# A change to a kernel

A Trainium2 kernel in raw Bass for eight cores. Each change is traced through the code before it is run; then its result is given, and at the end why.

## The inputs

From the reference program:

~~~python
D_MODEL = 1024
BATCH = 8
SEQ = 2048
DEPTH = 1
DEC_BATCH = 128
DEC_SEQ = 4
PAST_LEN = 16384
PAGE_SIZE = 128
N_META = 16
POOL_WIDTH = D_MODEL // 2
POOL_WINDOWS = (2, 4, 8, 16)
POOL_GROUPS = len(POOL_WINDOWS)
POOL_GROUP_DIM = POOL_WIDTH // POOL_GROUPS
POOL_BUF = max(POOL_WINDOWS) - 1
GLA_HEADS = 4
GLA_WIDTH = D_MODEL // 2
GLA_DV = GLA_WIDTH // GLA_HEADS
GLA_DK = GLA_DV // 2
GLA_KW = GLA_HEADS * GLA_DK
GLA_GATE_RANK = 16
GLA_TAU = 16.0
GLA_CHUNK = 64
D_FF = -(-8 * D_MODEL // (3 * 256)) * 256
EPS = 1e-6
_IN_SIZES = (POOL_WIDTH, GLA_KW, GLA_KW, GLA_WIDTH, GLA_WIDTH, GLA_GATE_RANK, D_MODEL, D_MODEL)
IN_DIM = sum(_IN_SIZES)
IN_SPLIT_IDX = tuple(int(s) for s in np.cumsum(_IN_SIZES)[:-1])
kernel_name = 'hybrid_pool_gla_gated_decoder_step'
def setup_inputs(seed: int = 0) -> dict:
    key = jax.random.key(seed)
    ks = jax.random.split(key, 20)
    f32 = jnp.float32
    nrm = lambda k, s, sc: jax.random.normal(k, s, f32) * sc
    return {
        'x_prompt': nrm(ks[0], (BATCH, SEQ, D_MODEL), 1.0),
        'x_sample': nrm(ks[1], (DEC_BATCH, DEC_SEQ, D_MODEL), 1.0),
        'state_pool': nrm(ks[2], (DEPTH, DEC_BATCH, POOL_BUF, POOL_WIDTH), 1.0),
        'state_gla': nrm(ks[3], (DEPTH, DEC_BATCH, GLA_HEADS, GLA_DK, GLA_DV), 1.0),
        'meta_tokens': nrm(ks[4], (N_META, D_MODEL), 1.0),
        'g_mix': 1.0 + nrm(ks[5], (DEPTH, D_MODEL), 0.05),
        'w_in': nrm(ks[6], (DEPTH, D_MODEL, IN_DIM), D_MODEL ** -0.5),
        'w_gk_up': nrm(ks[7], (DEPTH, GLA_GATE_RANK, GLA_KW), GLA_GATE_RANK ** -0.5),
        'b_gk': nrm(ks[8], (DEPTH, GLA_KW), 0.01),
        'w_pool_group': nrm(ks[9], (DEPTH, POOL_GROUPS, POOL_GROUP_DIM, POOL_GROUP_DIM), POOL_GROUP_DIM ** -0.5),
        'pool_scale': 1.0 + nrm(ks[10], (DEPTH, POOL_WIDTH), 0.1),
        'w_pool_proj': nrm(ks[11], (DEPTH, POOL_WIDTH, D_MODEL), POOL_WIDTH ** -0.5),
        'g_gla_norm': 1.0 + nrm(ks[12], (DEPTH, GLA_DV), 0.05),
        'w_gla_proj': nrm(ks[13], (DEPTH, GLA_WIDTH, D_MODEL), GLA_WIDTH ** -0.5),
        'w_out': nrm(ks[14], (DEPTH, D_MODEL, D_MODEL), D_MODEL ** -0.5),
        'g_ffn': 1.0 + nrm(ks[15], (DEPTH, D_MODEL), 0.05),
        'w_ffn_in': nrm(ks[16], (DEPTH, D_MODEL, 2 * D_FF), D_MODEL ** -0.5),
        'w_ffn_out': nrm(ks[17], (DEPTH, D_FF, D_MODEL), D_FF ** -0.5),
        'g_final': 1.0 + nrm(ks[18], (D_MODEL,), 0.05),
    }
~~~

## The kernel

This version passes the check below. Parts that the changes do not touch are left out, as marked.

~~~python
import numpy as np
from contextlib import ExitStack
import concourse.bass as bass
import concourse.mybir as mybir
from concourse.bass_utils import run_bass_kernel_spmd
F32 = mybir.dt.float32
BF16 = mybir.dt.bfloat16
AF = mybir.ActivationFunctionType
ALU = mybir.AluOpType
AX = mybir.AxisListType
D = 1024
NH = 4
DK = 64
DV = 128
DFF = 2816
EPS = 1e-6
SR = 80
NS = 64
PT = 1024
MC = PT + SR
SC = PT
MG = PT + NS
FF_GROUPS = [(0, 6), (6, 8), (14, 8)]
NRING = 4
NX = 3
C_ID = 0
C_MA = 128
C_MAS = 256
C_SEG = 336
C_D0 = 354
C_D0S = 866
C_GN = 946
C_GK = 1074
C_BG = 1202
C_PS = 1204
C_NB = 1208
NCS = 1210
BLK = {'S': (SC, SR), 'T': (SC, NS), 'A': (0, 512), 'B': (512, 512), 'X': (0, 364), 'Y': (364, 364), 'Z': (728, 360)}
UNITS = {0: ['S', 0, 1, 2, 3, 4, 5, 6, 7], 1: [0, 1, 2, 3, 4, 5, 6, 7]}
COLS = {0: ['X', 'Y', 'Z'], 1: ['A', 'B']}
def ucol(u):
    return (SC, SR, 8) if u == 'S' else (u * 128, 128, u)
def mcol(u):
    return (SC, NS, 8) if u == 'S' else (u * 128, 128, u)
def units_in(p, blk):
    c0, n = BLK[blk]
    return [u for u in UNITS[p] if mcol(u)[0] < c0 + n and mcol(u)[0] + mcol(u)[1] > c0]
def blocks_of(p, u):
    return [b for b in COLS[p] if u in units_in(p, b)]
# ... lines 50 to 58 left out
    same = (seg[:, None] == seg[None, :]) & (seg[:, None] >= 0)
# ... lines 60 to 70 left out
def slab_list():
    out = []
    for p in range(2):
        first = [('a', 0), ('a', 3), ('a', 2), ('a', 1), ('ssb', 0), ('a', 5)] if p == 0 else [('a', 3), ('a', 0), ('a', 2), ('a', 1)]
        out += [(p, k, x) for k, x in first + [('a', j) for j in (4, 6, 7, 8, 9, 10, 11)]]
        out += [(p, k, x) for k, x in [('f', 0), ('f', 1), ('f', 2), ('g', 0), ('g', 1)] + [('f', j) for j in range(3, 15)]]
    return out
SLABS = slab_list()
def plan():
# ... lines 80 to 83 left out
    def send():
        while ring['sent'] < min(len(SLABS), ring['limit']):
            j = ring['sent']
            if j >= NRING and j - NRING not in ring['done']:
                break
            add(('slab', j))
            ring['sent'] += 1
    def take(p, kind, x):
        send()
        j = ring['next']
        ring['next'] += 1
        assert SLABS[j] == (p, kind, x) and j < ring['sent'], (SLABS[j], p, kind, x)
        return j
    def drop(j):
        ring['done'].add(j)
        send()
    def stage(freed):
        sg['i'] ^= 1
        before, sg['held'][sg['i']] = sg['held'][sg['i']], freed
        return sg['i'], before
    def put(step):
        add(step)
        if step[0] == 'sB' and step[2] == 'S':
            drop(step[3])
    def spread(dense, side, t0, t1):
        acc, k = 0.0, 0
        for cost in dense:
            acc += cost
            want = max(0, min(len(side), int(len(side) * (acc - t0) / (t1 - t0))))
            while k < want:
                put(side[k])
                k += 1
        while k < len(side):
            put(side[k])
            k += 1
    def gk(p, blk, ci):
        s0 = stage(('scan', p, blk, 0))
        s1 = stage(('scan', p, blk, 1))
        add(('gk', p, blk, ci, s0, s1))
    late_gate = []
    def flush():
        while late_gate:
            add(late_gate.pop(0))
# ... lines 127 to 147 left out
    for p in range(2):
        has_s = p == 0
        units, cols = UNITS[p], COLS[p]
        if has_s:
# ... lines 152 to 232 left out
            jo = take(0, 'a', 2)
            for k, u in enumerate(units):
                add(('og', p, u, jo, stage(('G2', p, u))))
                if k == 0:
                    add(('win', 0, 'B', 2))
        else:
# ... lines 239 to 262 left out
            add(('pbp',))
            jo = take(1, 'a', 2)
            for u in units:
                add(('og', p, u, jo, stage(('G2', p, u))))
        drop(jo)
        jq = take(p, 'a', 1)
        if has_s:
            jss = take(0, 'ssb', 0)
            jp = take(0, 'a', 5)
            for j in range(4):
                add(('qk', 0, 'S', j, jq))
        for j in range(4):
            add(('qk', p, 'A', j, jq))
        add(('rot', 6))
        side = [('sA', p, units[0])]
        nU = len(units)
        for t in range(nU + 2):
            if t + 1 < nU:
                side.append(('sA', p, units[t + 1]))
            if p and 1 <= t <= nU:
                side.append(('sC', p, units[t - 1]))
            if t < nU:
                side.append(('sB', p, units[t]))
                if units[t] == 'S':
                    side[-1] += (jss,)
            if not p and 1 <= t <= nU:
                side.append(('sC', p, units[t - 1]))
            if 1 <= t <= nU:
                side.append(('sD', p, units[t - 1]))
            if t < nU:
                side.append(('sR', p, units[t]))
        held = {}
        def dense():
            if has_s:
                ring['limit'] = ring['sent']
            for j in range(4):
                add(('qk', p, 'B', j, jq))
                yield 1.73
                if has_s:
                    for half in range(2):
                        add(('wp', j, half, jp))
                    yield 0.44
            drop(jq)
            if has_s:
                drop(jp)
            j0 = take(p, 'a', 4)
            if has_s:
                for i, cost in enumerate(gate(p, 'a', 0, j0, None, cols[:1])):
                    if i < 5:
                        add(('winl', i))
                    yield cost
                flush()
                yield from gate(p, 'a', 0, j0, None, cols[1:])
            else:
                yield from gate(p, 'a', 0, j0, None, cols)
            drop(j0)
            j1 = take(p, 'a', 6)
# ... lines 320 to 326 left out
            else:
                yield from gate(p, 'b', 0, held['b0'], held['w'], cols[:1])
                yield from gate(p, 'b', 1, held['b1'], held['w'], cols[:1])
        spread(dense(), side, 2.0, 58.0 if has_s else 61.0)
        add(('rot', 8))
        ring['limit'] = len(SLABS)
# ... lines 333 to 365 left out
        add(('n2t', p, order[-1]))
        side, late = [], []
        if has_s:
            side += [('pf', k) for k in range(NX)]
            for k in range(8):
                side += [('pfs', k), ('pfa', k)]
            side.insert(12, ('smp', 4))
            late.append(('smq', 0))
        else:
            add(('gsp',))
        ticks = {'n': 0}
        def tick():
            ticks['n'] += 1
            if late and ticks['n'] % 2 == 0:
                add(late.pop(0))
            if ticks['n'] % 4 == 0 and side:
                s = side.pop(0)
                add(s)
                if s[0] == 'smp':
                    late.append(('smq', s[1]))
        fslab = 0
        for gi, (f0, nf) in enumerate(FF_GROUPS):
            last = gi == len(FF_GROUPS) - 1
            subs = []
            def ffn(blk, sub, n, js):
                for j in range(n):
                    key = (p, gi, sub + j, blk)
                    s = stage(('act',) + key)
                    if len(js) == 2:
                        add(('fg', key, js[0], j * 128, s))
                        add(('fu', key, js[1], j * 128, s[0]))
                    else:
                        add(('fg', key, js[0], j * 128, s))
                        add(('fu', key, js[0], 256 + j * 128, s[0]))
                    tick()
# ... lines 401 to 447 left out
            for u in order:
                if u == 'S':
                    add(('dS', gi, j0, j1))
                    add(('fs', p, u))
                    add(('ff', p, wait.pop(0)))
                    wait.append(u)
                    continue
                add(('dn', (p, gi, 0, u, 0), 512, j0))
# ... lines 456 to 476 left out
                if wait:
                    add(('ff', p, wait.pop(0)))
                wait.append(u)
            if p == 1:
                add(('fw', order[-1]))
# ... lines 482 to 487 left out
class Events:
    def __init__(self, nc, es, known):
        self.nc, self.es, self.known = nc, es, known
        self.sems, self.n, self.told = {}, {}, {}
    def up(self, sem, *key, by=1):
        if sem not in self.sems:
            self.sems[sem] = self.es.enter_context(self.nc.semaphore(sem))
            self.n[sem] = 0
        self.n[sem] += by
        self.told[key] = (sem, self.n[sem])
        return self.sems[sem], by
    def at(self, *key):
        sem, n = self.known.get(key, ('none', 1)) if self.known is not None else ('none', 1)
        if self.known and sem == 'none':
            raise KeyError(key)
        if sem not in self.sems:
            self.sems[sem] = self.es.enter_context(self.nc.semaphore(sem))
            self.n[sem] = 0
        return self.sems[sem], n
def build_program():
    counted, _ = emit(None)
    return emit(counted)[1]
def emit(known):
# ... lines 511 to 513 left out
    up, at = ev.up, ev.at
    def din(name, shape):
        return nc.dram_tensor(name, list(shape), F32, kind="ExternalInput").ap()
    def dout(name, shape):
        return nc.dram_tensor(name, list(shape), F32, kind="ExternalOutput").ap()
# ... lines 519 to 537 left out
    def sb(name, shape, dt=F32):
        return es.enter_context(nc.sbuf_tensor(name, list(shape), dt))
# ... lines 540 to 550 left out
    ident_b = sb("ident_b", [128, 128], BF16)
# ... lines 552 to 561 left out
    ofb = [sb(f"ofb{i}", [128, 512], BF16) for i in range(3)]
# ... lines 563 to 570 left out
    banks = [es.enter_context(nc.psum_tensor(f"ps{i}", [128, 512], F32)) for i in range(8)]
    def f32v(r, off, n):
        return r[:, off // 2:off // 2 + 2 * n].bitcast(F32)
    def bfv(r, off, n):
        return r[:, off // 2:off // 2 + n]
# ... lines 576 to 593 left out
    ofT = bfv(R4, 8960, 4 * MG).rearrange("p (h n) -> p h n", h=4)
# ... lines 595 to 605 left out
    def w8(j):
        return ring[j % NRING][:, :].rearrange("p (k n) -> p k n", k=8)
    def w4(j):
        return ring[j % NRING][:, :].rearrange("p (k n) -> p k n", k=4)
    def prep_bufs(blk):
        return [x.rearrange("p (c n) -> p c n", c=2) for x in {'S': prepS, 'A': prepA, 'B': prepB}[blk]]
    def cum_of(ci, n):
        return cumb[ci][:, 0:2 * n].rearrange("p (c n) -> p c n", c=2)
    def v_of(u):
        return vS if u == 'S' else vTM[:, u, :]
    def dec_of(p, u):
        return decS[:, :, 16:17] if u == 'S' else dec[p][:, :, u:u + 1]
    def dec_before(p, u):
        return dec_of(0, 7) if (p, u) == (1, 0) else dec_of(p, 'S' if u == 0 else u - 1)
    def unit_before(p, u, n=1):
        i = UNITS[p].index(u) - n
        return (p, UNITS[p][i]) if i >= 0 else ((0, UNITS[0][i]) if p else None)
# ... lines 623 to 625 left out
    def tensor_engine(e):
        held = [None] * 8
        rot = {'n': 8, 'i': 0}
        seen = set()
        def bank(key, freed, b=None):
            if b is None:
                rot['i'] = (rot['i'] + 1) % rot['n']
                b = rot['i']
            if held[b] is not None:
                e.wait_ge(*at(*held[b]))
            held[b] = freed
            bank_of[key] = b
            return banks[b]
        def slab(j, key):
            slab_last[j] = key
            if j not in seen:
                seen.add(j)
                if j > 0:
                    e.wait_ge(*at('slab', j))
        def once(*key):
            if key not in seen:
                seen.add(key)
                return True
            return False
        def feature(key, freed, wk, src, blk, K=8):
            c0, n = BLK[blk]
            out = bank(key, freed)[:, 0:n]
            for k in range(K):
                ins = e.matmul(out, lhsT=wk(k), rhs=src[:, k, c0:c0 + n], start=(k == 0), stop=(k == K - 1))
            return ins
        def token(key, freed, rk, src, u, K=8, n=512):
            c0, r, us = ucol(u) if key[0] == 'v' else mcol(u)
            out = bank(key, freed)[0:r, 0:n]
            for k in range(K):
                ins = e.matmul(out, lhsT=src[:, k, c0:c0 + r], rhs=rk(k), start=(k == 0), stop=(k == K - 1))
            return ins
        def sample(key, freed, r0, r1, src, K, n=512):
            out = bank(key, freed)
            for k in range(K):
                for hf, rk in enumerate((r0, r1)):
                    ins = e.matmul(out[64 * hf:64 * hf + 64, 0:n], lhsT=src[:, k, SC:SC + NS], rhs=rk(k),
                                   start=(k == 0), stop=(k == K - 1))
            return ins
        for s in steps:
# ... lines 670 to 757 left out
            elif what == 'qk':
                p, blk, c, j = s[1:]
                slab(j, ('qk', p, blk, c))
                ins = feature(('qk', p, blk, c), ('qkE', p, blk, c), lambda k: w8(j)[:, k, c * 128:(c + 1) * 128], hT,
                              'T' if blk == 'S' and c < 2 else blk)
                ins.then_inc(*up('qk_mm', 'qk', p, blk, c))
            elif what == 'rot':
                rot['n'] = s[1]
                rot['i'] %= s[1]
            elif what == 'wp':
                g, half, j = s[1:]
                slab(j, ('wp', g, half))
                e.wait_ge(*at('wps'))
                ins = e.matmul(bank(('wp', g, half), ('wpE', g, half))[:, :], lhsT=wg_s[:, g, :],
                               rhs=w4(j)[:, g, half * 512:(half + 1) * 512], start=True, stop=True)
                ins.then_inc(*up('pool_w', 'wp', g, half))
            elif what == 'sA':
# ... lines 775 to 777 left out
                if once('qkE', p, blk):
                    for c in range(4):
                        e.wait_ge(*at('qkE', p, blk, c))
                out = bank(('sc', p, u), ('am', p, u))
                n = mcol(u)[1]
                psv = out[0:n, :].rearrange("p (h n) -> p h n", h=4)
                for c in range(2):
# ... lines 785 to 787 left out
                if u in ('S', 0, 1):
                    pt = bank(('kT', p, u), ('kE', p, u))[:].bitcast(BF16)
                    for c in range(2):
                        ins = e.transpose(out=pt[0:r, c * 128:(c + 1) * 128], in_=keT[:, c, c0:c0 + r], identity=ident_b[:, :])
                    ins.then_inc(*up('k_tr', 'kT', p, u))
            elif what == 'sB':
                p, u = s[1:3]
                c0, r, us = ucol(u)
                i = UNITS[p].index(u)
                kl = kdm[0][0:SR, 0, :] if u == 'S' else keTM[:, u, :]
                if u == 'S':
# ... lines 799 to 804 left out
                e.wait_ge(*at('vE', p, u))
                out = bank(('kv', p, u), ('Sf', p, u))
                for c in range(2) if u != 'S' else ():
                    ins = e.matmul(out[:, c * 256:(c + 1) * 256], lhsT=kl[:, c * 128:(c + 1) * 128],
# ... lines 809 to 814 left out
                if u != 'S':
                    e.wait_ge(*at('Sb', *unit_before(p, u)))
                    bo = bank(('o', p, u), ('ob', p, u), 6 + i % 2)
                    sbo = Sb[(i + 1 - p) % 2]
                    for h in range(4):
                        hv = slice(h * 128, (h + 1) * 128)
                        e.matmul(bo[:, hv], lhsT=attm[i % 2][:, h, :], rhs=vTM[:, us, hv], start=True, stop=False)
                        ins = e.matmul(bo[:, hv], lhsT=qeZ[:, h, c0:c0 + 128], rhs=sbo[:, h // 2, :], start=False, stop=True)
                    ins.then_inc(*up('out_mm', 'o', p, u))
                else:
                    j = s[3]
                    slab(j, ('o', 0, 'S'))
                    sv = ring[j % NRING][:, :].rearrange("p (s c v) -> p s c v", s=16, c=2)
                    p1 = bank(('o', 0, 'S'), ('oTs',))
                    for h in range(4):
                        e.matmul(p1[:, h * NS:(h + 1) * NS], lhsT=vS[0:NS, h * 128:(h + 1) * 128],
                                 rhs=attm[0][0:NS, h, 0:NS], start=(h == 0), stop=False, skip_group_check=True)
                    for s_ in range(16):
                        for c in range(2):
                            o = p1[:, 2 * c * NS:(2 * c + 2) * NS].rearrange("p (e n) -> p e n", e=2)[:, :, 4 * s_:4 + 4 * s_]
                            ins = e.matmul(o, lhsT=sv[:, s_, c, :], rhs=qeZ[:, 2 * c:2 * c + 2, SC + 4 * s_:SC + 4 + 4 * s_],
                                           start=False, stop=(s_ == 15 and c == 1), skip_group_check=True)
                    ins.then_inc(*up('out_mm', 'o', 0, 'S'))
            elif what == 'sR':
                p, u = s[1:]
                if u == 'S':
                    e.wait_ge(*at('oTs'))
                    bo = bank(('oS',), ('ob', 0, 'S'), 6)
                    for h in (0, 2, 1, 3):
                        ins = e.matmul(bo[64 * (h // 2):64 * (h // 2) + 64, (h % 2) * 128:(h % 2 + 1) * 128],
                                       lhsT=sqb[:, h * NS:(h + 1) * NS], rhs=cs[:, C_ID:C_ID + 128], start=True, stop=True)
                    ins.then_inc(*up('out_mm', 'oS'))
            elif what == 'g1':
                key, j = s[1:3]
                p, kind, half, blk, c = key
                slab(j, ('g1',) + key)
                ins = feature(('g1',) + key, ('tanh',) + key, lambda k: w8(j)[:, k, c * 128:(c + 1) * 128], hT, blk)
                ins.then_inc(*up('gate_mm', 'g1', *key))
            elif what == 'g2':
                key, j = s[1:3]
                p, kind, half, blk, c = key
                oc = half * 4 + c
                if kind == 'a':
                    if once('wpE'):
                        e.wait_ge(*at('wpE', 3, 1))
                    for b in {'X': ['A'], 'Y': ['A', 'B'], 'Z': ['B', 'T'], 'A': ['A'], 'B': ['B']}[blk]:
                        if once('pooled', p, b):
                            e.wait_ge(*at('pooled', p, b, 3))
                else:
                    slab(j, ('g2',) + key)
                    for u in units_in(p, blk):
                        if once('ofT', p, u):
                            e.wait_ge(*at('ofT', p, u))
                            if u == 'S':
                                e.wait_ge(*at('ofTS'))
                ins = feature(('g2',) + key, ('mg' if kind == 'a' else 'mgb',) + key,
                              lambda k: (wprime if kind == 'a' else w4(j))[:, k, oc * 128:(oc + 1) * 128],
                              pooled if kind == 'a' else ofT, blk, K=4)
                ins.then_inc(*up('branch_mm', 'g2', *key))
            elif what == 'o':
                p, u, half, j = s[1:]
                slab(j, ('op', p, u, half))
                for blk in blocks_of(p, u):
                    if once('merged', p, blk):
                        e.wait_ge(*at('mg', p, 'b', 0, blk, 3))
                        e.wait_ge(*at('mg', p, 'b', 1, blk, 3))
                ins = token(('op', p, u, half), ('x2', p, u, half), lambda k: w8(j)[:, k, :], merged, u)
                ins.then_inc(*up('outproj_mm', 'op', p, u, half))
            elif what == 'oS':
                j0, j1 = s[1:]
                slab(j0, ('op', 0, 'S'))
                slab(j1, ('op', 0, 'S'))
                ins = sample(('op', 0, 'S'), ('x2', 0, 'S'), lambda k: w8(j0)[:, k, :], lambda k: w8(j1)[:, k, :], merged, 8)
                ins.then_inc(*up('outproj_mm', 'op', 0, 'S'))
            elif what in ('fg', 'fu'):
                key, j, w0, _ = s[1:]
                p, gi, f, blk = key
                slab(j, (what,) + key)
                if what == 'fg' and once('n2t', p, blk):
                    for u in units_in(p, blk):
                        e.wait_ge(*at('n2t', p, u))
                        if u == 'S':
# ... lines 897 to 921 left out
            elif what == 'smp':
                for c in (s[1], s[1] + 1):
                    e.wait_ge(*at('smk', c))
                    out = bank(('smp', c), ('smpA', c))
                    for s2 in range(2):
                        for h in range(4):
# ... lines 928 to 931 left out
    def scalar_engine(e):
        def ps(*key):
            return banks[bank_of[key]]
        def square(dst, src, r, us, *key):
            e.activation(out=dst[0:r, :], in_=src, func=AF.Square, scale=1.0 / 32.0,
                         accum_out=stat[0:r, us * 8:us * 8 + 1]).then_inc(*up('sumsq', 'sq', *key))
        sq_last = {'key': None}
        for s in steps:
            what = s[0]
            if what == 'setup':
                e.wait_ge(*at('negh'))
                e.activation(out=stat[0:1, 7:8], in_=negh[0:1, 0:1], func=AF.Square, scale=1.0, bias=0.0)
                e.wait_ge(*at('gmb'))
                e.activation(out=gmix_bc[:, 512:1024], in_=ps('gmb', 1)[:, :], func=AF.Copy).then_inc(*up('gain_hi', 'gmixhi'))
            elif what == 'n1s':
                i = s[1]
                u = UNITS[0][i]
                c0, r, us = ucol(u)
                e.wait_ge(*at('x', 0, u))
# ... lines 951 to 953 left out
            elif what == 'nT':
                i = s[1]
                u = UNITS[0][i]
                c0, r, us = ucol(u)
                e.wait_ge(*at('nT', i))
                bb = ps('nT', i)[:].bitcast(BF16)
                e.activation(out=hT[:, :, c0:c0 + r], in_=bb.rearrange("p (c n) -> p c n", c=8)[:, :, 0:r],
                             func=AF.Copy).then_inc(*up('norm_out', 'hT', 0, u))
            elif what == 'u':
                p, blk, g = s[1:4]
                e.wait_ge(*at('u', p, blk, g))
                if blk == 'S':
                    e.activation(out=Eb[:, g, 15:31], in_=ps('u', p, blk, g)[:, NS:SR], func=AF.Copy).then_inc(*up('u_out', 'uM', g))
                    if g == 0:
                        e.wait_ge(*at('d_hist'))
                    e.activation(out=xe[g][:, :, 15:19], in_=ps('u', p, blk, g)[:, 0:NS].rearrange("p (s t) -> p s t", s=16),
                                 func=AF.Copy).then_inc(*up('u_out', 'uE', p, blk, g))
                    continue
                e0 = 31 if blk == 'A' else 543
                if p == 1 and blk == 'A':
                    if g == 0:
                        e.wait_ge(*at('n1a', 1, 7))
                        e.wait_ge(*at('exps', 1, 'A'))
                    e.activation(out=Eb[:, g, 16:31], in_=Ehist[:, g, :], func=AF.Copy).then_inc(*up('u_out', 'uH', g))
                e.activation(out=Eb[:, g, e0:e0 + 512], in_=ps('u', p, blk, g)[:, 0:512],
                             func=AF.Copy).then_inc(*up('u_out', 'uE', p, blk, g))
                if blk == 'B':
                    e.wait_ge(*at('uE', p, blk, g))
                    if p == 1:
                        e.wait_ge(*at('uH', g))
                    e.activation(out=Ehist[:, g, :], in_=Eb[:, g, 1040:1055], func=AF.Copy).then_inc(*up('u_out', 'uT', p, g))
            elif what == 'v':
                p, u = s[1:3]
                if p == 1:
                    us = ucol(u)[2]
                    e.wait_ge(*at('v', p, u))
                    e.activation(out=vTM[:, us, :], in_=ps('v', p, u)[:, :], func=AF.Copy).then_inc(*up('v_out_act', 'vE', p, u))
            elif what == 'zr':
                p, blk = s[1:]
# ... lines 993 to 995 left out
                if before:
                    e.wait_ge(*at('gk', *before))
                e.activation(out=zrT[:, 0:n], in_=ps('zr', p, blk)[:, 0:n], func=AF.Copy).then_inc(*up('rank_out', 'zrE', p, blk))
            elif what == 'gk':
                p, blk, ci, *sg = s[1:]
# ... lines 1001 to 1004 left out
                for c in range(2):
                    if sg[c][1]:
                        e.wait_ge(*at(*sg[c][1]))
                    e.activation(out=sgt[sg[c][0]][:, 0:n], in_=ps('gk', p, blk, c)[:, 0:n], func=AF.Exp, scale=-1.0,
                                 bias=cs[:, C_NB + c:C_NB + c + 1]).then_inc(*up('decay_exp', 'gexp', p, blk, c))
                for c in range(2):
                    e.wait_ge(*at('gexp', p, blk, c))
                    e.activation(out=sgt[sg[c][0]][:, 0:n], in_=sgt[sg[c][0]][:, 0:n], func=AF.Ln, scale=1.0,
                                 bias=1.0).then_inc(*up('decay_ln', 'gln', p, blk, c))
            elif what == 'exps':
# ... lines 1015 to 1020 left out
                if (p, blk) == (1, 'A'):
                    e.wait_ge(*at('stored', 6))
                    e.wait_ge(*at('stored', 7))
                e.activation(out=eT, in_=cum_of(ci, n), func=AF.Exp, scale=-1.0 / 16.0).then_inc(*up('decay_e', 'eT', p, blk))
                e.activation(out=eiT, in_=cum_of(ci, n), func=AF.Exp, scale=1.0 / 16.0).then_inc(*up('decay_e', 'exps', p, blk))
            elif what == 'og':
                p, u, j, (si, before) = s[1:]
# ... lines 1028 to 1030 left out
                n = 256 if u == 'S' else 512
                e.activation(out=sgt[si][:, 0:n], in_=ps('og', p, u)[:, 0:n], func=AF.Silu).then_inc(*up('og_out', 'ogE', p, u))
            elif what == 'wp':
                g, half, j = s[1:]
                e.wait_ge(*at('wp', g, half))
                e.activation(out=wprime[:, g, half * 512:(half + 1) * 512], in_=ps('wp', g, half)[:, :],
                             func=AF.Copy).then_inc(*up('pool_wo', 'wpE', g, half))
            elif what == 'sA':
                p, u = s[1:]
                if u in ('S', 0, 1):
                    r = ucol(u)[1]
                    e.wait_ge(*at('kT', p, u))
                    kt = keS if u == 'S' else keTM[:, u, :]
                    e.activation(out=kt[0:r, :], in_=ps('kT', p, u)[:].bitcast(BF16)[0:r, 0:256],
                                 func=AF.Copy).then_inc(*up('k_out', 'kE', p, u))
            elif what == 'sB':
                p, u = s[1:3]
                i = UNITS[p].index(u)
                e.wait_ge(*at('Sf', p, u))
                old = unit_before(p, u, 2)
                if old and old != (0, 'S'):
                    e.wait_ge(*at('o', *unit_before(p, u)))
                for c in range(2):
                    e.activation(out=Sb[(i + p) % 2][:, c, :], in_=Sf[:, c, :], func=AF.Copy,
                                 scale=dec_of(p, u)[:, c, :]).then_inc(*up('state_b', 'Sb', p, u))
                if u == 'S':
                    e.wait_ge(*at('o', 0, 'S'))
                    e.wait_ge(*at('swin', 3))
                    e.activation(out=sqb[:, 0:4 * NS], in_=ps('o', 0, 'S')[:, 0:4 * NS], func=AF.Copy).then_inc(*up('sample_o', 'oTs'))
            elif what == 'sR':
                p, u = s[1:]
                n = 256 if u == 'S' else 512
                before = unit_before(p, u)
                e.wait_ge(*(at('oS') if u == 'S' else at('o', p, u)))
                if before:
                    e.wait_ge(*at('red', *before))
                src = ps('oS') if u == 'S' else ps('o', p, u)
                e.activation(out=sqb[:, 0:n], in_=src[:, 0:n], func=AF.Square, scale=DV ** -0.5).then_inc(*up('head_sq', 'hsq', p, u))
            elif what == 'g1':
                key, j, (si, before) = s[1:]
                n = BLK[key[3]][1]
                e.wait_ge(*at('g1', *key))
                if before:
                    e.wait_ge(*at(*before))
                e.activation(out=sgt[si][:, 0:n], in_=ps('g1', *key)[:, 0:n], func=AF.Tanh, scale=0.5).then_inc(*up('gate_out', 'tanh', *key))
            elif what == 'n2s':
                p, u = s[1:]
                if u == 'S':
                    e.wait_ge(*at('x2', 0, 'S'))
                    square(hbS, xS, 128, 8, 'n2', 0, 'S')
                else:
                    e.wait_ge(*at('x2', p, u, 1))
                    square(hb1[u], xres[:, u, :], 128, u, 'n2', p, u)
            elif what == 'smq':
                for c in (s[1], s[1] + 1):
                    e.wait_ge(*at('smpA', c))
                    for s2 in range(2):
                        for c2 in range(2):
                            x = Sall[:, c * 512 + (s2 * 2 + c2) * 128:c * 512 + (s2 * 2 + c2 + 1) * 128]
                            e.activation(out=x, in_=x, func=AF.Copy,
                                         scale=decS[:, c2, 2 * c + s2:2 * c + s2 + 1]).then_inc(*up('sample_st', 'smpD', c))
            elif what == 'gsp':
                e.wait_ge(*at('red', 1, 7))
                for c in range(2):
                    e.activation(out=sqb[:, c * 128:(c + 1) * 128], in_=Sf[:, c, :], func=AF.Copy,
                                 scale=dec_of(1, 7)[:, c, :]).then_inc(*up('state_last', 'gspE'))
            elif what == 'pfs':
# ... lines 1098 to 1100 left out
            elif what == 'fg':
# ... lines 1102 to 1104 left out
                if before:
                    e.wait_ge(*at(*before))
                e.activation(out=sgt[si][:, 0:n], in_=ps('fg', *key)[:, 0:n], func=AF.Silu).then_inc(*up('silu', 'silu', *key))
            elif what == 'fs':
                p, u = s[1:]
# ... lines 1110 to 1121 left out
            elif what == 'fq':
# ... lines 1123 to 1126 left out
                e.wait_ge(*at(*key))
                e.activation(out=junk[:, c0:c0 + n], in_=xres[:, 7, c0:c0 + n], func=AF.Square, scale=1.0 / 32.0,
                             accum_out=gst[:, 8 * k:8 * k + 1]).then_inc(*up('sumsq', 'fq', k))
            elif what == 'fw':
                yb = xg[:, 640:1024]
                e.wait_ge(*at('last_r'))
                e.wait_ge(*at('xg', 2))
                e.activation(out=yb, in_=yb, func=AF.Copy, scale=stat[:, 16:17]).then_inc(*up('last_y', 'yb'))
    def vector_engine(e):
        def ps(*key):
            return banks[bank_of[key]]
        def sums(p, blk, g, wt, freed):
# ... lines 1139 to 1141 left out
            E = Eb[:, g, e0:e0 + n]
# ... lines 1143 to 1146 left out
            e.tensor_tensor(out=wt[0][:, 0:ln], in0=E[:, 1:n], in1=E[:, 0:ln], op=ALU.add).then_inc(*up('sums', 'sum', p, blk, g, 0))
# ... lines 1148 to 1164 left out
        def scaled(x, dst, g_bc, r, us, *key):
            e.wait_ge(*at('rstd', *key))
            return e.scalar_tensor_tensor(out=dst[0:r, :], in0=x, scalar=stat[0:r, us * 8 + 2:us * 8 + 3], in1=g_bc[0:r, :],
                                          op0=ALU.mult, op1=ALU.mult)
# ... lines 1169 to 1172 left out
        for s in steps:
            what = s[0]
            if what == 'setup':
                e.memset(zrT[0:64, 0:128], 1.0).then_inc(*up('init', 'ones'))
                e.memset(qeZ[:, :, :], 0.0).then_inc(*up('init', 'qz'))
                e.wait_ge(*at('d_id'))
                e.tensor_copy(out=ident_b[:, :], in_=cs[:, C_ID:C_ID + 128]).then_inc(*up('init', 'ident'))
                e.wait_ge(*at('gmb'))
                e.tensor_copy(out=gmix_bc[:, 0:512], in_=ps('gmb', 0)[:, :]).then_inc(*up('init', 'gmixlo'))
# ... lines 1182 to 1218 left out
            elif what == 'decs':
# ... lines 1220 to 1222 left out
                if blk == 'S':
                    e.tensor_copy(out=decS[:, :, 0:16], in_=eT[:, :, 3:NS:4]).then_inc(*up('decay_k', 'decS0'))
                    e.tensor_copy(out=decS[:, :, 16:17], in_=eT[:, :, SR - 1:SR]).then_inc(*up('decay_k', 'dec', 0, 'S'))
                else:
                    k0 = 0 if blk == 'A' else 4
                    e.tensor_copy(out=dec[p][:, :, k0:k0 + 4], in_=eT[:, :, 127:512:128]).then_inc(*up('decay_k', 'dec', p, blk))
            elif what == 'og' and s[1] == 1:
                p, u, j, (si, before) = s[1:]
                e.wait_ge(*at('ogE', p, u))
# ... lines 1232 to 1234 left out
            elif what == 'qk':
# ... lines 1236 to 1239 left out
                pq = ps('qk', p, blk, j)
                if blk == 'S' and j < 2:
                    n = NS
                if j == 0:
                    e.wait_ge(*at('exps', p, blk))
# ... lines 1245 to 1247 left out
                if j < 2:
                    for h in range(2):
                        pr = slice(h * 64, h * 64 + 64)
                        e.scalar_tensor_tensor(out=qeZ[pr, 2 * c + h, c0:c0 + n], in0=pq[pr, 0:n], scalar=DK ** -0.5, in1=eT[pr, c, 0:n],
                                               op0=ALU.mult, op1=ALU.mult).then_inc(*up('qk_out', 'qkE', p, blk, j))
                else:
# ... lines 1254 to 1257 left out
            elif what == 'sA':
                p, u = s[1:]
                c0, r, us = mcol(u)
                i = UNITS[p].index(u)
                mk = cs[0:r, C_MAS:C_MAS + NS] if u == 'S' else cs[0:r, C_MA:C_MA + 128]
                e.wait_ge(*at('sc', p, u))
                if i >= 2:
                    e.wait_ge(*at('o', p, UNITS[p][i - 2]))
                e.tensor_tensor(out=attm[i % 2][0:r, :, 0:r], in0=ps('sc', p, u)[0:r, :].rearrange("p (h n) -> p h n", h=4)[:, :, 0:r],
                                in1=mk.unsqueeze(1).to_broadcast([r, 4, r]), op=ALU.mult).then_inc(*up('att', 'am', p, u))
            elif what == 'sB':
# ... lines 1269 to 1277 left out
                else:
                    e.wait_ge(*at('Sb', *unit_before(p, u)))
                    e.wait_ge(*at('Sf', *unit_before(p, u)))
                    if (p, u) == (1, 0):
                        e.wait_ge(*at('dec', 1, 'A'))
                        e.wait_ge(*at('dec', 1, 'B'))
                    for c in range(2):
                        for h in range(2):
                            pr = slice(h * 64, h * 64 + 64)
                            e.scalar_tensor_tensor(out=Sf[pr, c, :], in0=Sf[pr, c, :], scalar=dec_before(p, u)[pr, c, :],
                                                   in1=pk[pr, c * 256 + h * 128:c * 256 + (h + 1) * 128],
                                                   op0=ALU.mult, op1=ALU.add).then_inc(*up('state', 'Sf', p, u))
            elif what == 'sR':
                p, u = s[1:]
                nh = 2 if u == 'S' else 4
                i = UNITS[p].index(u)
                col = gst[:, (i % 2) * 8:(i % 2) * 8 + nh]
                e.wait_ge(*at('hsq', p, u))
                if unit_before(p, u, 2):
                    e.wait_ge(*at('ob', *unit_before(p, u, 2)))
                e.tensor_reduce(out=col, in_=sqb[:, 0:128 * nh].rearrange("p (h v) -> p h v", h=nh), op=ALU.add,
                                axis=AX.X).then_inc(*up('head_sum', 'red', p, u))
            elif what == 'sC':
                p, u = s[1:]
                us = ucol(u)[2]
                i = UNITS[p].index(u)
                bo = ps('oS') if u == 'S' else ps('o', p, u)
                e.wait_ge(*at('rstd', 'head', p, u))
                e.wait_ge(*at('G2', p, u))
                if unit_before(p, u, 3):
                    e.wait_ge(*at('ofT', *unit_before(p, u, 3)))
                if (p, u) == (0, 2):
                    e.wait_ge(*at('ofTS'))
                for h in range(2 if u == 'S' else 4):
                    hv = slice(h * 128, (h + 1) * 128)
                    e.scalar_tensor_tensor(out=ofb[i % 3][:, hv], in0=bo[:, hv], scalar=gst[:, (i % 2) * 8 + h:(i % 2) * 8 + h + 1],
                                           in1=G2[:, us, hv], op0=ALU.mult, op1=ALU.mult).then_inc(*up('head_out', 'ob', p, u))
            elif what == 'winl':
                if not late:
                    late.append(sums(0, 'B', 3, [gfin_bc[:, 0:544], gffn_bc[:, 0:544]], [('pbs',)]))
                next(late[0], None)
            elif what == 'gm':
                key, si = s[1:]
                p, kind, half, blk, c = key
                c0, n = BLK[blk]
                mg = merged[:, half * 4 + c, c0:c0 + n]
                sg = sgt[si][:, 0:n]
                if (kind, half, blk, c) == ('a', 0, COLS[p][0], 0):
                    e.wait_ge(*at('pooled', p, 'B', 2 if p == 0 else 3))
                if p == 0 and (kind, half, blk, c) == ('a', 0, 'Y', 0):
                    e.wait_ge(*at('pooled', 0, 'B', 3))
                e.wait_ge(*at('tanh', *key))
                e.wait_ge(*at('g2', *key))
                py = ps('g2', *key)[:, 0:n]
                if kind == 'a':
                    e.scalar_tensor_tensor(out=mg, in0=sg, scalar=1.0, in1=py, op0=ALU.add, op1=ALU.mult).then_inc(*up('merge', 'mg', *key))
                else:
                    e.scalar_tensor_tensor(out=sg, in0=sg, scalar=1.0, in1=py, op0=ALU.add, op1=ALU.mult).then_inc(*up('merge', 'mgb', *key))
                    e.wait_ge(*at('mgb', *key))
                    e.tensor_tensor(out=mg, in0=mg, in1=sg, op=ALU.add).then_inc(*up('merge', 'mg', *key))
            elif what == 'o':
                p, u, half, j = s[1:]
                c0, r, us = mcol(u)
                xh = xres[0:r, us, half * 512:(half + 1) * 512]
                e.wait_ge(*at('op', p, u, half))
# ... lines 1343 to 1387 left out
            elif what == 'dn':
                key, n, j = s[1:]
                p, gi, half, u, n0 = key
                c0, r, us = mcol(u)
                xh = xres[0:r, us, half * 512 + n0:half * 512 + n0 + n]
                e.wait_ge(*at(*x_last[u, half]))
# ... lines 1394 to 1442 left out
    def gpsimd_engine(e):
        def power(col, n, r, *key):
            a, b, c = col[0:r, 0:n], col[0:r, n:2 * n], col[0:r, 0:n]
            if n == 1:
                b, c = col[0:r, 1:2], col[0:r, 2:3]
            e.tensor_scalar(out=b, in0=a, scalar1=EPS, scalar2=None, op0=ALU.add).then_inc(*up('eps', 'eps', *key))
            e.wait_ge(*at('eps', *key))
            e.tensor_tensor(out=c, in0=b, in1=negh[0:r, 0:n], op=ALU.pow).then_inc(*up('rstd', 'rstd', *key))
        def sample_power(kind):
            e.wait_ge(*at('other', kind))
            e.tensor_scalar(out=stat[:, 65:66], in0=stat[:, 64:65], scalar1=stat[:, 67:68], scalar2=EPS, op0=ALU.add,
                            op1=ALU.add).then_inc(*up('eps', 'eps', kind, 0, 'S'))
            e.wait_ge(*at('eps', kind, 0, 'S'))
            e.tensor_tensor(out=stat[:, 66:67], in0=stat[:, 65:66], in1=negh[:, 0:1], op=ALU.pow).then_inc(*up('rstd', 'rstd', kind, 0, 'S'))
        for s in steps:
# ... lines 1458 to 1493 left out
            elif what == 'swin':
# ... lines 1495 to 1498 left out
                E = xe[g]
# ... lines 1500 to 1526 left out
            elif what == 'og' and s[1] == 0:
# ... lines 1528 to 1533 left out
                e.tensor_tensor(out=G2[:, us, 0:nh * 128].rearrange("p (h v) -> p h v", h=nh),
                                in0=sgt[si][:, 0:nh * 128].rearrange("p (h v) -> p h v", h=nh),
                                in1=gn_bc.unsqueeze(1).to_broadcast([128, nh, 128]), op=ALU.mult).then_inc(*up('gain2_p', 'G2', p, u))
            elif what == 'sB' and s[2] == 'S':
                e.wait_ge(*at('kE', 0, 'S'))
                e.tensor_scalar(out=kdm[0][0:SR, 0, :], in0=keS[0:SR, :], scalar1=cs[0:SR, C_SEG + 16:C_SEG + 17], scalar2=None,
                                op0=ALU.mult).then_inc(*up('meta_k', 'kl'))
            elif what == 'sR':
                p, u = s[1:]
                i = UNITS[p].index(u)
                e.wait_ge(*at('red', p, u))
                power(gst[:, (i % 2) * 8:(i % 2) * 8 + 8], 2 if u == 'S' else 4, 128, 'head', p, u)
# ... lines 1546 to 1566 left out
    def sync_engine(e):
        turn = {'n': 0, 'held': [None] * 4}
        def transpose(out, in_, *key):
            turn['n'] = (turn['n'] + 1) % 4
            q = turn['n']
            if turn['held'][q]:
                e.wait_ge(*at(*turn['held'][q]))
            turn['held'][q] = key
            e.dma_start(out=out, in_=in_, transpose=True).then_inc(*up(f'd_tr{q}', *key, by=16))
        def exchange(kind):
            e.wait_ge(*at('sq', kind, 0, 'S'))
            if kind == 'fin':
                e.wait_ge(*at('rstd', 'n2', 0, 'S'))
            e.dma_start(out=stat[0:64, 67:68], in_=stat[64:128, 64:65]).then_inc(*up('d_other', 'other', kind, 0, by=16))
            e.dma_start(out=stat[64:128, 67:68], in_=stat[0:64, 64:65]).then_inc(*up('d_other', 'other', kind, by=16))
        def sample_gains(g, i):
            for hf in range(2):
                e.dma_start(out=gS[64 * hf:64 * hf + 64, :],
                            in_=g[64 * hf:64 * hf + 64, 512 * hf:512 * hf + 512]).then_inc(*up('d_gS', 'gS', i, by=16))
        for s in steps:
            what = s[0]
            if what == 'setup':
# ... lines 1589 to 1591 left out
                e.dma_start(out=cs[:, 0:128], in_=cst[:, 0:128]).then_inc(*up('d_id', 'd_id', by=16))
            elif what == 'x' and s[1] == 1:
                u = s[2]
                e.wait_ge(*at('yd', 0, u))
                e.dma_start(out=xres[:, u, :], in_=xp[PT + u * 128:PT + u * 128 + 128, :]).then_inc(*up(f'd_xb{u}', 'x', 1, u, by=16))
            elif what == 'pbs':
                e.wait_ge(*at('uE', 0, 'S', 3))
                for i in range(2):
                    e.dma_start(out=pbs[:, i, :], in_=(gfin_bc, gffn_bc)[i][:, 0:608]).then_inc(*up('d_pbs', 'pbs', by=16))
            elif what == 'pbp':
                e.wait_ge(*at('uT', 1, 3))
                e.dma_start(out=pbp[:, :, :], in_=Ehist[:, :, :]).then_inc(*up('d_pbp', 'pbp', by=16))
            elif what == 'qk':
                p, blk, j = s[1:4]
                c0, n = BLK[blk]
                if blk != 'S' and j >= 2:
                    c = j - 2
                    e.wait_ge(*at('qkE', p, blk, j))
                    if c == 0:
                        e.wait_ge(*at('exps', p, 'B'))
                    if blk == 'A':
                        transpose(keTM[:, 2:4, c * 128:(c + 1) * 128], keT[:, c, 256:512], 'kM', p, blk, c)
                    else:
                        transpose(keTM[:, 4:8, c * 128:(c + 1) * 128], keT[:, c, 512:1024], 'kM', p, blk, c)
            elif what == 'sD':
                p, u = s[1:]
                c0, r, us = mcol(u)
                e.wait_ge(*at('ob', p, u))
                if u == 'S':
                    transpose(ofT[:, 0:2, c0:c0 + r], ofb[0][0:64, 0:256], 'ofT', 0, 'S')
                    transpose(ofT[:, 2:4, c0:c0 + r], ofb[0][64:128, 0:256], 'ofTS')
                else:
                    transpose(ofT[:, :, c0:c0 + r], ofb[UNITS[p].index(u) % 3][:, :], 'ofT', p, u)
            elif what == 'gf':
                e.wait_ge(*at('pbs'))
                e.wait_ge(*at('swin', 3))
                e.wait_ge(*at('pooled', 0, 'B', 3))
                e.dma_start(out=gffn_bc[:, :], in_=g_ffn[:, :]).then_inc(*up('d_gf', 'gf', 0, by=16))
                e.dma_start(out=gfin_bc[:, :], in_=g_fin[:, :]).then_inc(*up('d_gf', 'gf', by=16))
                e.wait_ge(*at('n1a', 0, 0))
                for hf in range(2):
                    e.dma_start(out=xS[64 * hf:64 * hf + 64, :],
                                in_=xm[0:NS, 512 * hf:512 * hf + 512]).then_inc(*up('d_gS', 'xS', by=16))
                sample_gains(g_ffn, 0)
            elif what == 'sin':
                e.wait_ge(*at('g2', 0, 'b', 1, 'Z', 3))
                for i in range(2):
                    e.dma_start(out=Sall[:, i * 2048:(i + 1) * 2048],
                                in_=sgla[:, 8 * i:8 * i + 8].rearrange("p s c v -> p (s c v)")).then_inc(*up(f'd_sin{i}', 'sin', i, by=16))
            elif what == 'n2t':
                p, u = s[1:]
                c0, r, us = mcol(u)
                e.wait_ge(*at('n2a', p, u))
                if u == 'S':
                    transpose(hT[:, 0:4, c0:c0 + r], hbS[0:64, :], 'n2t', 0, 'S')
                    transpose(hT[:, 4:8, c0:c0 + r], hbS[64:128, :], 'n2tS')
                    sample_gains(g_fin, 1)
                else:
                    transpose(hT[:, :, c0:c0 + r], hb1[u], 'n2t', p, u)
            elif what == 'n2s' and s[2] == 'S':
                exchange('n2')
            elif what == 'fs' and s[2] == 'S':
                exchange('fin')
            elif what == 'smq':
                for c in (s[1], s[1] + 1):
# ... lines 1657 to 1659 left out
                    e.dma_start(out=gss[:, 2 * c:2 * c + 2].rearrange("p s c v -> p (s c v)"),
                                in_=Sall[:, c * 512:(c + 1) * 512]).then_inc(*up(f'd_so{c % 2}', 'stored', c, by=16))
            elif what == 'pf' or (what == 'pfa' and s[1] + NX < 8):
                k = s[1] if what == 'pf' else s[1] + NX
                if what == 'pf':
# ... lines 1665 to 1712 left out
_CONSTS = None
def kernel(x_prompt, x_sample, state_pool, state_gla, meta_tokens, g_mix, w_in, w_gk_up, b_gk,
# ... lines 1715 to 1717 left out
    if _CONSTS is None:
        _CONSTS = _build_consts()
# ... lines 1720 to 1723 left out
    def tile_k(w):
        k = w.shape[0] // 128
        return w.reshape(k, 128, w.shape[1]).transpose(1, 0, 2).reshape(128, k * w.shape[1])
# ... lines 1727 to 1770 left out
    R = res.results
# ... lines 1772 to 1781 left out
~~~

## The check

Each version is built for the chip and then run in the instruction-level simulator with its race detector on. The run must end, and the outputs must be finite and agree with the reference within bounds. A version can fail by a data race, a semaphore race, a deadlock, NaN or inf, wrong values, a read of memory that it has not written, or a refusal by the build. The simulator fills memory that was never written with NaN and refuses most reads of bytes that still belong to an earlier tile. The race detector takes semaphore waits and drains, with what follows from them, as order. Queue order serves between TensorE's matmuls and transposes, except in the row-tile case below; on another engine it does not order a compute instruction's write after an earlier compute instruction's read, whatever the distance. It also counts as data races, when nothing orders them, two engines on one PSUM bank and 32-partition quadrant, reads included; two matmuls from different row tiles of one tiling mode into one bank and quadrant; and two Pool instructions in which different Q7 cores both read or both write the same 16 partitions, the cores being counted from each operand's start partition. A wait on an engine's compute instruction covers its earlier compute instructions. Most reads of SBUF or PSUM bytes last written under another tensor's name are refused, padding included.

## Change 1, to the kernel above

~~~diff
--- before.py
+++ after.py
@@ -287,8 +287,10 @@
                     side[-1] += (jss,)
             if not p and 1 <= t <= nU:
                 side.append(('sC', p, units[t - 1]))
-            if 1 <= t <= nU:
+            if p and 1 <= t <= nU:
                 side.append(('sD', p, units[t - 1]))
+            if not p and t >= 2:
+                side.append(('sT', units[t - 2]))
             if t < nU:
                 side.append(('sR', p, units[t]))
         held = {}
@@ -844,6 +846,15 @@
                         ins = e.matmul(bo[64 * (h // 2):64 * (h // 2) + 64, (h % 2) * 128:(h % 2 + 1) * 128],
                                        lhsT=sqb[:, h * NS:(h + 1) * NS], rhs=cs[:, C_ID:C_ID + 128], start=True, stop=True)
                     ins.then_inc(*up('out_mm', 'oS'))
+            elif what == 'sT':
+                u = s[1]
+                c0, r, us = mcol(u)
+                e.wait_ge(*at('ob', 0, u))
+                ob = ofb[UNITS[0].index(u) % 3]
+                bb = bank(('oT', u), ('ofT', 0, u))[:].bitcast(BF16)
+                for h in range(2 if u == 'S' else 4):
+                    ins = e.transpose(out=bb[:, h * 128:(h + 1) * 128], in_=ob[:, h * 128:(h + 1) * 128], identity=ident_b[:, :])
+                ins.then_inc(*up('out_tr', 'oT', u))
             elif what == 'g1':
                 key, j = s[1:3]
                 p, kind, half, blk, c = key
@@ -865,8 +876,6 @@
                     for u in units_in(p, blk):
                         if once('ofT', p, u):
                             e.wait_ge(*at('ofT', p, u))
-                            if u == 'S':
-                                e.wait_ge(*at('ofTS'))
                 ins = feature(('g2',) + key, ('mg' if kind == 'a' else 'mgb',) + key,
                               lambda k: (wprime if kind == 'a' else w4(j))[:, k, oc * 128:(oc + 1) * 128],
                               pooled if kind == 'a' else ofT, blk, K=4)
@@ -1066,6 +1075,17 @@
                     e.wait_ge(*at('red', *before))
                 src = ps('oS') if u == 'S' else ps('o', p, u)
                 e.activation(out=sqb[:, 0:n], in_=src[:, 0:n], func=AF.Square, scale=DV ** -0.5).then_inc(*up('head_sq', 'hsq', p, u))
+            elif what == 'sT':
+                u = s[1]
+                c0, r, us = mcol(u)
+                e.wait_ge(*at('oT', u))
+                bb = ps('oT', u)[:].bitcast(BF16)
+                if u == 'S':
+                    e.activation(out=ofT[:, :, c0:c0 + r].rearrange("p (a b) n -> p a b n", a=2),
+                                 in_=bb[:, 0:256].rearrange("p (b a n) -> p a b n", a=2, b=2), func=AF.Copy).then_inc(*up('out_t', 'ofT', 0, u))
+                else:
+                    e.activation(out=ofT[:, :, c0:c0 + r], in_=bb[:, 0:512].rearrange("p (h n) -> p h n", h=4),
+                                 func=AF.Copy).then_inc(*up('out_t', 'ofT', 0, u))
             elif what == 'g1':
                 key, j, (si, before) = s[1:]
                 n = BLK[key[3]][1]
@@ -1304,10 +1324,10 @@
                 bo = ps('oS') if u == 'S' else ps('o', p, u)
                 e.wait_ge(*at('rstd', 'head', p, u))
                 e.wait_ge(*at('G2', p, u))
-                if unit_before(p, u, 3):
-                    e.wait_ge(*at('ofT', *unit_before(p, u, 3)))
-                if (p, u) == (0, 2):
-                    e.wait_ge(*at('ofTS'))
+                if i >= 3:
+                    e.wait_ge(*(at('oT', UNITS[0][i - 3]) if p == 0 else at('ofT', 1, UNITS[1][i - 3])))
+                elif p == 1:
+                    e.wait_ge(*at('oT', UNITS[0][6 + i]))
                 for h in range(2 if u == 'S' else 4):
                     hv = slice(h * 128, (h + 1) * 128)
                     e.scalar_tensor_tensor(out=ofb[i % 3][:, hv], in0=bo[:, hv], scalar=gst[:, (i % 2) * 8 + h:(i % 2) * 8 + h + 1],
@@ -1617,11 +1637,7 @@
                 p, u = s[1:]
                 c0, r, us = mcol(u)
                 e.wait_ge(*at('ob', p, u))
-                if u == 'S':
-                    transpose(ofT[:, 0:2, c0:c0 + r], ofb[0][0:64, 0:256], 'ofT', 0, 'S')
-                    transpose(ofT[:, 2:4, c0:c0 + r], ofb[0][64:128, 0:256], 'ofTS')
-                else:
-                    transpose(ofT[:, :, c0:c0 + r], ofb[UNITS[p].index(u) % 3][:, :], 'ofT', p, u)
+                transpose(ofT[:, :, c0:c0 + r], ofb[UNITS[p].index(u) % 3][:, :], 'ofT', p, u)
             elif what == 'gf':
                 e.wait_ge(*at('pbs'))
                 e.wait_ge(*at('swin', 3))
~~~

### Trace

1. Hunks, in order.
 - plan: for p=0, `sD` leaves the side list and `('sT', units[t - 2])` enters for t≥2; p=1 keeps `sD`.
 - TensorE: new `sT` waits `ob`, takes a rotating bank, makes 2 or 4 bf16 transposes, and raises `out_tr` with key `('oT', u)`.
 - TensorE `g2`: the `ofTS` wait goes.
 - ScalarE: new `sT` waits `oT`, copies PSUM into `ofT`, and raises `out_t` with key `('ofT', 0, u)`.
 - VectorE `sC`: the waits guarding reuse of `ofb` are rewritten.
 - sync `sD`: the 'S' branch goes.

2. Are all nine units emitted? nU=9, so t runs 0..10. At t=2 the step is `sT 'S'`, at t=6 it is unit 3, at t=10 it is `units[8]`, unit 7. The side list had 9 each of sA, sB, sC, sD, sR; it still has 45 entries. Every `('ofT', 0, u)` therefore has a producer, and `Events.at` finds it on the second emission.

3. Does `sT` depend on later steps? At trip t, `sT units[t-2]` needs `ob` from `sC units[t-2]`, put at trip t-1. That needs `rstd` and, through it, `red`, `hsq` and `o`, all from trip t-2. VectorE `sC` with i≥3 waits `oT` of unit i-3: sC sits at t=i+1, that sT at t=i-1. For 'S', `sR` at t=0 makes `oS` before sC at t=1. Every edge points backward in the list.

4. TensorE now makes the transposes itself, so a `g2` of kind 'b' listed before its `sT` would block TensorE on its own later work. Where does 'b' begin in p=0? Part of `dense` is left out. A size estimate is possible: qk and wp cost 4×2.17=8.7; a K=8 plus K=4 chunk of 364 columns is 12×364/2400≈1.8, 12 of them ≈21.8 per half, so both 'a' halves end near 52. At 52, (52.3-2)/56 of 45 gives about 40 side entries. Cumulative list lengths are 4, 8, then 13, 18, 23, 28, 33, 38 for t=2..7, 42, 44, 45. Block X covers units 0 to 2; sT of unit 2 is at t=5, within the first 28. A block-X 'b' pass of 4 chunks takes the estimate to 59.6, past 58, where the whole side list is emitted. On these figures each `sT` precedes its reader.

5. Bank rotation. `rot` is 6 here, banks 0..5, with the regular units' `o` on 6 and 7. `bank(('oT', u), ('ofT', 0, u))` waits for the previous holder's release, then holds until the ScalarE copy. The new holder's release is the same list entry on ScalarE, which waits only on `oT`. Previous holders: `sc` by `am`, `kv` by `Sf`, `kT` by `kE`, `g1` by `tanh`, all released at their own step. `g2` is released by `gm`, and `late_gate` may delay that entry; those lines are left out. Each trip from t=2 to t=7 now uses three banks rather than two (sc, kv, oT). If a gm is one chunk late, about 1.5 side entries per chunk means roughly one extra allocation beside the next g1 and g2, under the six needed to come round. The printed lines show no cycle here, though the delay is unseen.

6. Operands. `bank[:].bitcast(BF16)` is [128, 1024]. Each transpose takes `ob[:, h*128:(h+1)*128]`, [128,128] bf16, with `ident_b` bf16 [128,128], and writes 128 columns. Four use 1024 bytes of a 2048-byte bank. The Trainium skill's PSUM page says a 2-byte transpose writes slots in pairs and clears the bank's bits; runs of 128 at unit step start on a word, so each element lands in place, and nothing accumulates in this bank. ScalarE may read bf16 from PSUM, and the output is SBUF.

7. The 'S' layout: `oS` puts head h on partitions 64*(h//2).. and columns (h%2)*128. So `ofb[0]` row a*64+n, column block b, is head 2a+b. After transposing, PSUM column b*128+a*64+n holds head 2a+b, token n. The copy reads `"p (b a n) -> p a b n"` (2×2×64=256 columns) and writes `ofT` as `(a b)` with h=2a+b. The values match. `ofb[0]` columns 0:256 are all 128 rows written by sC with h=0,1, so no unwritten byte is read. `c0=1024`, r=64 ends at MG=1088.

8. A regular unit: PSUM column h*128+n gives `ofT[:, h, c0+n]`, 128 tokens, four heads; right.

9. `ofb` reuse. Unit index i uses slot i%3. In p=0, i=3 waits `oT 'S'`, the TensorE read of slot 0; i=8 waits index 5. In p=1, i=0,1,2 wait `oT UNITS[0][6+i]`, indices 6, 7, 8, slots 0, 1, 2. From i=3 the wait is the p=1 DMA key. The old `ofTS` wait guarded a second DMA that no longer exists, so its removal leaves no reader uncovered.

10. `ofT` itself. ScalarE's write follows `oT`, which follows `ob`: order at least as strong as the DMA had from `ob`. The matmul reads wait `('ofT', 0, u)` for every unit in the block. In p=1 the DMA write waits `ob(1,u)`; that comes through `o(1,u)` on TensorE, after p=0's `g2` reads, which themselves waited the ScalarE writes. Earlier users of those R4 bytes are in left-out lines; ScalarE's own history and `oT` cover VectorE and TensorE, and ScalarE has also waited `swin` 3 in sB 'S'.

11. PSUM sharing: TensorE may rewrite the bank only after `out_t`; ScalarE reads only after the last transpose, and TensorE starts and completes in order. No two engines meet on the bank.

12. Sync loses its p=0 `ob` waits. `gf` has its own: `pbs`, `swin`, `pooled`, `n1a`. `sin` waits `g2 0 b 1 Z 3`, after all p=0 `ofT` reads. p=1 `qk` transposes wait `qkE`, which follows TensorE's later matmuls. Where `xS` and `gS` lie is left out, so whether the lost waits guarded them is not shown. The `d_tr` rotation shifts, but `turn['held']` still lets only one DMA at a time raise each semaphore.

13. Semaphores: `out_tr` is raised by TensorE alone and `out_t` by ScalarE alone, once per unit.

14. Weighing: no fault follows from the printed lines. The remaining exposures are the unseen gm delay against six banks and the unseen addresses of `xS`/`gS`. The riskiest new access is the VectorE overwrite of `ofb` across the p boundary, closed by `e.wait_ge(*at('oT', UNITS[0][6 + i]))`. The forecast is that the version passes.

Verdict before the run: it passes the check (chance of passing: 77 in 100).

### Result

The version passed the check. It also gave the right result on a Trainium2 chip.

## Why change 1 passed

A near version failed with a data race:

~~~text
PsumBankConflict: PSUM bank conflict (core 0): PE WRITE(ps2) and the earlier PE WRITE(ps2) both use PSUM bank 2, partitions 0-31, and nothing orders them: the earlier instruction is PE instruction #625 and engine PE is only synchronized with PE instructions through #589. PSUM collision: two Tensor Engine matmuls from different row tiles (stationary operands at SBUF partitions 0 and 64, tiling mode 64x128) write the same PSUM bank quadrant (partitions 0-127 and 0-127) without ordering. The PE array runs different row tiles of one tiling mode concurrently; on trn2 this is NRT error 1004 (PSUM_COLLISION) at 4 or more fp32 columns per matmul and silently wrong sums at 1-2 columns.
[cut]
~~~

From that version to this one:

~~~diff
--- before.py
+++ after.py
@@ -853,10 +853,6 @@
                 ob = ofb[UNITS[0].index(u) % 3]
                 bb = bank(('oT', u), ('ofT', 0, u))[:].bitcast(BF16)
-                for h in range(4):
-                    if u == 'S':
-                        pr = slice(64 * (h // 2), 64 * (h // 2) + 64)
-                        ins = e.transpose(out=bb[:, h * NS:(h + 1) * NS], in_=ob[pr, (h % 2) * 128:(h % 2 + 1) * 128], identity=ident_b[pr, pr])
-                    else:
-                        ins = e.transpose(out=bb[:, h * 128:(h + 1) * 128], in_=ob[:, h * 128:(h + 1) * 128], identity=ident_b[:, :])
+                for h in range(2 if u == 'S' else 4):
+                    ins = e.transpose(out=bb[:, h * 128:(h + 1) * 128], in_=ob[:, h * 128:(h + 1) * 128], identity=ident_b[:, :])
                 ins.then_inc(*up('out_tr', 'oT', u))
             elif what == 'g1':
@@ -1084,6 +1080,11 @@
                 c0, r, us = mcol(u)
                 e.wait_ge(*at('oT', u))
-                e.activation(out=ofT[:, :, c0:c0 + r], in_=ps('oT', u)[:].bitcast(BF16)[:, 0:4 * r].rearrange("p (h n) -> p h n", h=4),
-                             func=AF.Copy).then_inc(*up('out_t', 'ofT', 0, u))
+                bb = ps('oT', u)[:].bitcast(BF16)
+                if u == 'S':
+                    e.activation(out=ofT[:, :, c0:c0 + r].rearrange("p (a b) n -> p a b n", a=2),
+                                 in_=bb[:, 0:256].rearrange("p (b a n) -> p a b n", a=2, b=2), func=AF.Copy).then_inc(*up('out_t', 'ofT', 0, u))
+                else:
+                    e.activation(out=ofT[:, :, c0:c0 + r], in_=bb[:, 0:512].rearrange("p (h n) -> p h n", h=4),
+                                 func=AF.Copy).then_inc(*up('out_t', 'ofT', 0, u))
             elif what == 'g1':
                 key, j, (si, before) = s[1:]
~~~

The change could most easily have broken at the sample unit. Its head pairs sit on different halves of `ofb[0]`, since `sR` writes head h at output partitions `64 * (h // 2)`. The near version transposed each half separately: `pr = slice(64 * (h // 2), 64 * (h // 2) + 64)` with `identity=ident_b[pr, pr]`. That made stationary operands at SBUF partitions 0 and 64, two row tiles in mode 64x128, both writing one bank.

The message states the rule: such matmuls run concurrently and queue order does not separate them. The PSUM page agrees that different row tiles may not access one bank at the same time. The message does not name the source line; its shapes fit the `sT` 'S' transposes, and these are the only TensorE instructions that differ in the version that passed.

In this version `for h in range(2 if u == 'S' else 4)` transposes all 128 partitions of `ob` against `ident_b[:, :]`. Each instruction uses every row, so no two row tiles exist and TensorE order suffices. Head order is then restored in the ScalarE copy: column b·128+a·64+n holds head 2a+b, and `"p (b a n) -> p a b n"` written to `(a b)` puts it at h=2a+b.

Reuse of `ofb` across the pass boundary is held by `e.wait_ge(*at('oT', UNITS[0][6 + i]))`.

The trace in hindsight. The forecast was right. Steps 6 and 7 decided it: full 128x128 transposes, and 'S' values that land on the right heads. Step 11 closes the bank on "TensorE starts and completes in order" without saying that all the transposes use the same full row tile, the condition the near version broke.

In step 12, "still lets only one DMA at a time raise each semaphore" holds for `d_tr` through `turn['held']`.

Steps 4 and 5 rested on estimates of the left-out `gate` and the left-out part of `dense`; step 12 left open where `xS` and `gS` lie. The pass settles these doubts for the checker, and the chip run gave the right result.

To carry over. When a DMA transpose moves to TensorE, check the start partitions of the stationary operands of all instructions writing one PSUM bank and quadrant: halves at 0 and 64 in one tiling mode are different row tiles that queue order does not separate, while full 128-row transposes are one.
